# A change to a kernel

A Trainium2 kernel in raw Bass. Each change is traced through the code before it is run; then its result is given, and at the end why.

## The inputs

From the reference program:

~~~python
D_MODEL = 1024
BATCH = 1
SEQ = 1024
DEPTH = 1
CHUNK = 64
Q_BLOCK = 128
EPS = 1e-6
NEG_INF = -1e30
MLA_HEADS = 4
MLA_NOPE = 128
MLA_ROPE = 64
MLA_V = 128
Q_LORA = 256
KV_LORA = 128
ROPE_THETA = 10000.0
RWKV_HEADS = 8
RWKV_HD = 64
RWKV_W = RWKV_HEADS * RWKV_HD
DECAY_LORA = 64
AAA_LORA = 64
GATE_LORA = 128
LNX_EPS = 64e-5
MLA_OUT = MLA_HEADS * MLA_V
MIX_W = MLA_OUT + RWKV_W
MLA_IN = Q_LORA + KV_LORA + MLA_ROPE
RWKV_IN = 3 * RWKV_W + DECAY_LORA + AAA_LORA + GATE_LORA
IN_COLS = MLA_IN + RWKV_IN
MEM_TOKENS = 256
XA_HEADS = 4
XA_HD = D_MODEL // XA_HEADS
PEER_HEADS = 8
N_KEYS = 128
N_EXPERTS = N_KEYS * N_KEYS
PEER_TOPK = 16
PEER_QDIM = 256
PEER_HALF = PEER_QDIM // 2
TOKEN_BLOCK = 128
kernel_name = "hybrid_mla_rwkv7_peer_block"
~~~

The reference program's inputs, by name, type and shape:

~~~text
x: float32 [1, 1024, 1024]
mem: float32 [1, 256, 1024]
positions: int32 [1, 1024]
norm_mix_g: float32 [1, 1024]
w_in: float32 [1, 1024, 2240]
shift_mu: float32 [1, 1792]
q_norm_g: float32 [1, 256]
kv_norm_g: float32 [1, 128]
w_uq: float32 [1, 256, 768]
w_ukv: float32 [1, 128, 1024]
rw_w0: float32 [1, 512]
rw_w_up: float32 [1, 64, 512]
rw_a0: float32 [1, 512]
rw_a_up: float32 [1, 64, 512]
rw_g_up: float32 [1, 128, 512]
rw_k_k: float32 [1, 512]
rw_k_a: float32 [1, 512]
rw_r_k: float32 [1, 8, 64]
rw_lnx_w: float32 [1, 512]
rw_lnx_b: float32 [1, 512]
w_out: float32 [1, 1024, 1024]
norm_xa_g: float32 [1, 1024]
norm_mem_g: float32 [1, 1024]
xa_wq: float32 [1, 1024, 1024]
xa_wk: float32 [1, 1024, 1024]
xa_wv: float32 [1, 1024, 1024]
xa_wo: float32 [1, 1024, 1024]
norm_ffn_g: float32 [1, 1024]
peer_wq: float32 [1, 1024, 2048]
peer_keys: float32 [1, 8, 2, 128, 128]
expert_u: float32 [1, 16384, 1024]
expert_v: float32 [1, 16384, 1024]
final_norm_g: float32 [1024]
~~~

## The kernel

This version passes the check below. Parts that the changes do not touch are left out, as marked.

~~~python
from contextlib import ExitStack
import concourse.bass as bass
import numpy as np
from concourse import mybir
F32 = mybir.dt.float32
F32R = mybir.dt.float32r
I32 = mybir.dt.int32
U32 = mybir.dt.uint32
ALU = mybir.AluOpType
ACT = mybir.ActivationFunctionType
AX = mybir.AxisListType
P = 128
D = 1024
T = 1024
# ... lines 15 to 19 left out
ROPE = 64
# ... lines 21 to 23 left out
PAIRS = 4
CH = 64
# ... lines 26 to 40 left out
class Stage:
# ... lines 42 to 45 left out
    def __exit__(self, *e):
        done = self.stack.__exit__(*e)
# ... lines 48 to 51 left out
    def sb(self, name, shape, dt=F32):
        return self.stack.enter_context(self.nc.sbuf_tensor(f"{self.name}_{name}", shape, dt))
    def psum(self, name, shape, dt=F32):
        return self.stack.enter_context(self.nc.psum_tensor(f"{self.name}_{name}", shape, dt))
    def sem(self, name):
        self.sems.append(self.nc.alloc_semaphore(f"{self.name}_{name}"))
        return self.sems[-1]
    def block(self):
        return self.stack.enter_context(self.nc.Block())
def col(consts, name, i=0, rows=P):
# ... lines 62 to 66 left out
def build_constants(nc, consts, cols_d):
    with Stage(nc, "const") as st:
        loaded, made = st.sem("loaded"), st.sem("made")
# ... lines 70 to 75 left out
        def _(pool):
            nc.gpsimd.memset(consts["ones"][:, :], 1.0)
            nc.gpsimd.memset(consts["eps"][:, 0:1], EPS)
            nc.gpsimd.memset(consts["eps"][:, 1:2], LNX_EPS).then_inc(made, 1)
            nc.gpsimd.memset(consts["ident"][:, :], 0.0).then_inc(made, 1)
            pool.wait_ge(made, 2)
            nc.gpsimd.affine_select(out=consts["ident"][:, :], in_=consts["ident"][:, :], compare_op=ALU.not_equal,
                                    fill=1.0, base=0, pattern=[[-1, P]], channel_multiplier=1).then_inc(made, 1)
            bd = consts["headones"]
            nc.gpsimd.memset(bd[:, :], 1.0).then_inc(made, 1)
            pool.wait_ge(made, 4)
            nc.gpsimd.memset(bd[0:64, 64:128], 0.0).then_inc(made, 1)
            nc.gpsimd.memset(bd[64:128, 0:64], 0.0).then_inc(made, 1)
            rot = consts["rot"]
            nc.gpsimd.memset(rot[:, :], 0.0).then_inc(made, 1)
            pool.wait_ge(made, 7)
            nc.gpsimd.affine_select(out=rot[:, 0:32], in_=rot[:, 0:32], compare_op=ALU.not_equal, fill=-1.0,
# ... lines 93 to 111 stand in the diff
                nc.gpsimd.memset(m4[0:64, i, 64:128], 0.0).then_inc(made, 1)
                n += 1
            nc.gpsimd.affine_select(out=low[:, :], in_=low[:, :], compare_op=ALU.is_ge, fill=0.0, base=-1,
                                    pattern=[[-1, P]], channel_multiplier=1).then_inc(made, 1)
            n += 1
            pool.wait_ge(made, n)
            nc.gpsimd.memset(low[64:128, 0:64], 0.0).then_inc(made, 1)
            n += 1
            pool.wait_ge(made, n)
            for l in range(6):
                b = 1 << l
                v = lv[:, l, :].rearrange("p (j y) -> p j y", y=2 * b)
                nc.gpsimd.memset(v[:, :, b:2 * b], 0.0).then_inc(made, 1)
                n += 1
                pool.wait_ge(made, n)
                nc.gpsimd.affine_select(out=v[:, :, 0:b], in_=v[:, :, 0:b], compare_op=ALU.is_ge, fill=0.0,
                                        base=-b, pattern=[[-2 * b, P // (2 * b)], [0, b]],
                                        channel_multiplier=1).then_inc(made, 1)
                n += 1
                pool.wait_ge(made, n)
                nc.gpsimd.affine_select(out=v[:, :, 0:b], in_=v[:, :, 0:b], compare_op=ALU.is_ge, fill=0.0,
                                        base=2 * b - 1, pattern=[[2 * b, P // (2 * b)], [0, b]],
# ... lines 134 to 145 stand in the diff
    halves = [(a, min(HALF, width - a)) for a in range(0, width, HALF)]
    with Stage(nc, name) as st:
        sq = st.sb("sq", [P, 2, width])
        std = st.sb("std", [P, width])
        sums = [st.psum(f"sums{i}", [P, HALF]) for i in range(len(halves))]
# ... lines 151 to 154 left out
        def _(sp):
            if load is not None:
                for kc in range(KC):
                    sp.dma_start(src[:, kc, :], load[kc]).then_inc(loaded, 16)
        @block.scalar
        def _(act):
            for kc in range(KC):
# ... lines 162 to 165 left out
                nc.scalar.activation(sq[:, kc % 2, :], src[:, kc, :], ACT.Square).then_inc(sq_ready, 1)
# ... lines 167 to 175 left out
                    last = nc.tensor.matmul(sums[i][:, 0:w], consts["ones"][:, :], sq[:, kc % 2, a:a + w],
                                            start=(kc == 0), stop=(kc == KC - 1))
# ... lines 178 to 188 left out
class SplitInput:
    def __init__(self, nc, st, consts, src, gain=None, high=None, low=None, rstd=None):
        self.nc, self.consts, self.src, self.gain = nc, consts, src, gain
        self.high = st.sb("high", [P, KC, T], F32R) if high is None else high
        self.low = st.sb("low", [P, KC, T], F32R) if low is None else low
# ... lines 194 to 203 left out
    def part(self, kc):
        return self.scaled[:, kc % 2, :] if self.gain else self.src[:, kc, :]
    def highs(self, act, loaded=None):
        for kc in range(KC):
# ... lines 208 to 211 left out
            self.nc.scalar.activation(self.high[:, kc, :], self.part(kc), ACT.Copy).then_inc(self.high_ready, 1)
# ... lines 213 to 221 left out
    def add_squares(self, pool):
        for m in range(KC // 2):
# ... lines 224 to 226 left out
            self.nc.gpsimd.tensor_tensor(self.acc[:, m % 2, :], self.sq[:, 0, :], self.sq[:, 1, :],
                                         ALU.add).then_inc(self.sq_added, 1)
# ... lines 229 to 231 left out
            last = self.nc.tensor.matmul(self.sums[:, h, :], self.consts["ones"][:, :],
                                         self.acc[:, m % 2, h * HALF:(h + 1) * HALF],
                                         start=(m == 0), stop=(m == KC // 2 - 1))
# ... lines 235 to 257 left out
class Projection:
# ... lines 259 to 280 left out
    def high(self, act, i, k):
        act.wait_ge(self.w_ready[i], k)
        self.nc.scalar.activation(self.wh[i][:, :], self.raw[i][:, :], ACT.Copy).then_inc(self.w_high, 1)
    def low(self, dve, i, tile):
# ... lines 285 to 293 left out
    def highs(self, act, after=None):
# ... lines 295 to 300 left out
    def first_lows(self, dve, loaded=None):
        dve.nop().then_inc(self.taken, 2)
# ... lines 303 to 318 left out
    def products(self, pe, after=None):
# ... lines 320 to 347 left out
def project_in_stage(nc, consts, x_d, xT, weights, feats_d):
    with Stage(nc, "pin") as st:
# ... lines 350 to 382 left out
        def _(dve):
# ... lines 384 to 388 left out
            def take(i, tile):
                nc.vector.tensor_tensor(raw[i][:, 1:T + 1], proj.product(i), x.rstd[:, :], ALU.mult
                                        ).then_inc(proj.taken, 1)
                at = bass.ds(tile + mu0, 1) if not isinstance(tile, int) else slice(tile + mu0, tile + mu0 + 1)
# ... lines 393 to 444 left out
                nc.tensor.matmul(rot_ps[:, h, :], consts["rot"][:, :], kr[:, h * HALF:(h + 1) * HALF],
                                 start=True, stop=True).then_inc(rot_ready, 1)
# ... lines 447 to 449 left out
                    last = nc.tensor.matmul(sums[:, (f // 2) * 2 + h, :], consts["ones"][:, :],
                                            sq[:, f, h * HALF:(h + 1) * HALF], start=(f != 1), stop=(f != 0))
# ... lines 452 to 474 left out
            nc.vector.tensor_scalar(ang[:, :], ang[:, :], col(consts, "inv", 0, ROPE), None, ALU.mult)
# ... lines 476 to 491 left out
def mla_stage(nc, consts, feats, cos, sin, krope, mix, w_q, w_kv, gates_d):
# ... lines 493 to 496 left out
    before = [sum(groups[:i]) for i in range(NT + 1)]
    with Stage(nc, "mla") as st:
# ... lines 499 to 533 left out
        def _(pe):
            def scores(h, i):
                pe.wait_ge(x_taken, h * takes + (1 + (3 if i == 0 else 3 + i)))
                dst = x[(i + 1) % 2]
# ... lines 538 to 577 left out
                    last = nc.tensor.matmul(x[0][:, a, :], consts["rot"][:, :], qraw[:, a * HALF:(a + 1) * HALF],
                                            start=True, stop=True)
# ... lines 580 to 597 left out
        def _(act):
# ... lines 599 to 604 left out
            nc.scalar.activation(rsum[:, 0:1], consts["ones"][:, 0:1], ACT.Copy).then_inc(x_taken, 1)
            nc.scalar.activation(rsum[:, 1:2], consts["ones"][:, 0:1], ACT.Copy).then_inc(pt_taken, 2)
            with act.Fori(0, MLA_HEADS) as h:
                act.wait_ge(x_full, h * fills + 1)
                act.wait_ge(rope_done, h + 1)
                nc.scalar.activation(qraw[:, :], x[0][0:ROPE, :, :].rearrange("p a b -> p (a b)"),
                                     ACT.Copy).then_inc(x_taken, 1)
                act.wait_ge(x_full, h * fills + 2)
                nc.scalar.activation(qn[:, :], x[1][:, :, :].rearrange("p a b -> p (a b)"),
                                     ACT.Copy).then_inc(x_taken, 1)
                act.wait_ge(x_full, h * fills + 4)
                nc.scalar.activation(kn[:, :], x[1][:, :, :].rearrange("p a b -> p (a b)"),
                                     ACT.Copy).then_inc(x_taken, 1)
                act.wait_ge(x_full, h * fills + 5)
                act.wait_ge(po_taken, h * NT + 2)
                nc.scalar.activation(v[:, :, :].rearrange("p a b -> p (a b)"),
                                     x[0][:, :, :].rearrange("p a b -> p (a b)"), ACT.Copy).then_inc(x_taken, 1)
                exps(h, 0)
                for i in range(NT):
                    for g in range(groups[i]):
# ... lines 625 to 629 left out
                        nc.scalar.activation(prT[i % 2][:, 4 * g:4 * g + m, :], pt[n % 2][:, 0:m, :],
                                             ACT.Copy).then_inc(pt_taken, 1)
# ... lines 632 to 634 left out
        def _(dve):
# ... lines 636 to 657 left out
            with dve.Fori(0, MLA_HEADS) as h:
# ... lines 659 to 664 left out
                nc.vector.tensor_tensor(qr[:, :], qr[:, :], qrot[:, :], ALU.add).then_inc(rope_done, 1)
# ... lines 666 to 673 left out
def rwkv_stage(nc, consts, feats_d, w_up_d, a_up_d, g_up_d, mix):
    decay = float(np.exp(-0.5))
    W = PAIRS * P
    with Stage(nc, "rwkv") as st:
# ... lines 678 to 681 left out
        def tile4(name, n=1):
            return st.sb(name, [P, PAIRS * n, P])
        sgw, al, gate, cum, prev, rem = (tile4(x) for x in ("sgw", "al", "gate", "cum", "prev", "rem"))
        w_t, w_inv, w_prev, w_rem = (tile4(x) for x in ("w_t", "w_inv", "w_prev", "w_rem"))
        kkr, sqk, nrm, kap, b, ta, k2 = (tile4(x) for x in ("kkr", "sqk", "nrm", "kap", "b", "ta", "k2"))
        ktrt = st.sb("ktrt", [P, PAIRS, 2, P])
# ... lines 688 to 700 stand in the diff
        state = [tile4(f"state{c}") for c in range(2)]
        ysb, yc, sqy, std = (tile4(x) for x in ("ysb", "yc", "sqy", "std"))
        bank = [st.psum(f"bank{i}", [P, PAIRS, P]) for i in range(8)]
        rt_keep = tile4("rt_keep")
        per_tile = {}
        def sem(name, n):
            per_tile[name] = (st.sem(name), n)
            return name
        for name, n in (("loaded", 64), ("pre", 2), ("biased", 2), ("gated", 1), ("sig", 2), ("cums", 1), ("kk", 1),
# ... lines 710 to 721 stand in the diff
        def flat(x):
# ... lines 723 to 730 stand in the diff
            def wait(self, name, k):
                s, n = per_tile[name]
                self.eng.wait_ge(s, self.t * n + (self.ahead * n + k))
            def tokens(self):
                if isinstance(self.t, int):
                    return slice((self.t + self.ahead) * P, (self.t + self.ahead + 1) * P)
# ... lines 737 to 748 left out
        def _(sp):
# ... lines 750 to 756 left out
            sp.dma_start(w_up[:, :], w_up_d).then_inc(w_loaded, 16)
            sp.dma_start(a_up[:, :], a_up_d).then_inc(w_loaded, 16)
            sp.dma_start(g_up[:, :], g_up_d).then_inc(w_loaded, 16)
            load(slice(0, P), None)
            with sp.Fori(0, NT - 1) as t:
                start = sp.snap(t * P + P)
                Tile(sp, t).wait("bonus", 1)
                load(bass.ds(start, P), Tile(sp, t))
        @block.tensor
        def _(pe):
# ... lines 767 to 782 left out
                    inc(nc.tensor.matmul(flat(bank[6]), consts["headones"][:, :], flat(sqk), start=True, stop=True),
                        "norms")
            def matrices(w, before):
# ... lines 786 to 796 left out
                        last = nc.tensor.transpose(bank[6 + n % 2][:, f, :], src(f), consts["ident"][:, :])
# ... lines 798 to 800 left out
                        inc(nc.tensor.matmul(flat(bank[0]), consts["headones"][:, :], flat(ysb), start=True,
                                             stop=True), "mean")
                if before:
                    before.wait("sqy", 1)
                    inc(nc.tensor.matmul(flat(bank[1]), consts["headones"][:, :], flat(sqy), start=True, stop=True),
                        "var")
                w.wait("khbh", 1)
                for h in range(2 * PAIRS):
                    f, rows = h // 2, slice(64 * (h % 2), 64 * (h % 2) + 64)
                    if h >= 4:
# ... lines 811 to 824 stand in the diff
                    before.wait("std", 1)
                inc(nc.tensor.matmul(flat(bank[1]), consts["headones"][:, :], flat(rk), start=True, stop=True),
                    "bonus_mm")
                w.wait("masked", 8)
                for h in range(2 * PAIRS):
                    last = nc.tensor.matmul(bank[3][:, h // 2, 64 * (h % 2):64 * (h % 2) + 64], gm[:, h, 0, :],
# ... lines 831 to 849 stand in the diff
                        inc(last, "gate_mm")
# ... lines 851 to 874 stand in the diff
                    for f in range(PAIRS):
                        last = nc.tensor.matmul(bank[c][:, f, :],
                                                nu[rows, 0, 2 * f:2 * f + 2, :].rearrange("p h c -> p (h c)"),
                                                br_t[rows, f, :], start=True, stop=True)
                    inc(last, "at_mm")
                    for f in range(PAIRS):
                        nc.tensor.matmul(bank[2 + c][:, f, :], kr_t[rows, f, :], v_t[rows, f, :],
                                         start=True, stop=False)
                        last = nc.tensor.matmul(bank[2 + c][:, f, :], br_t[rows, f, :],
                                                nu[rows, 1, 2 * f:2 * f + 2, :].rearrange("p h c -> p (h c)"),
                                                start=False, stop=True)
# ... lines 886 to 898 stand in the diff
                    w.wait("state", c + 1)
                    for f in range(PAIRS):
                        last = nc.tensor.matmul(bank[5][:, f, c * CH:(c + 1) * CH], state[c][:, f, :],
                                                q1[:, f, c * CH:(c + 1) * CH], start=False, stop=(c == 1),
                                                skip_group_check=True)
                    if c == 1:
                        inc(last, "y_mm")
                    w.wait("at", c + 1)
# ... lines 907 to 912 left out
            pe.wait_ge(w_loaded, 48)
# ... lines 914 to 916 left out
            inc(nc.tensor.matmul(flat(bank[0]), consts["headones"][:, :], flat(ysb), start=True, stop=True), "mean")
            w.wait("sqy", 1)
            inc(nc.tensor.matmul(flat(bank[1]), consts["headones"][:, :], flat(sqy), start=True, stop=True), "var")
        @block.scalar
        def _(act):
            def prepare(w, step, before):
# ... lines 923 to 933 left out
                if step == 3:
# ... lines 935 to 937 left out
                    if before:
                        before.wait("diag", 2)
# ... lines 940 to 947 left out
            def norm_std(w):
                w.wait("var", 1)
                w.wait("copied", 2)
                inc(nc.scalar.activation(flat(std), flat(bank[1]), ACT.Sqrt, bias=consts["eps"][:, 1:2],
                                         scale=1.0 / CH), "std")
            def matrices(w, before):
                for n, dst in enumerate((rhsU[:, :, 0:64], kr_t, br_t, v_t)):
                    w.wait("trans", n + 1)
                    src = bank[6 + n % 2]
# ... lines 957 to 964 left out
                    norm_std(before)
                    before.wait("q1", 1)
                inc(nc.scalar.activation(rt_keep[:, :, :], ktrt[:, :, 1, :], ACT.Copy), "kept")
                w.wait("ux", 1)
                inc(nc.scalar.activation(rhsU[:, :, 64:128], flat(bank[3]).rearrange("p (h c) -> p h c", c=64),
# ... lines 970 to 980 stand in the diff
                    if l == 2:
                        prepare_next(0)
# ... lines 983 to 989 stand in the diff
                prepare_next(5)
                w.wait("y_mm", 1)
                inc(nc.scalar.activation(flat(ysb), flat(bank[5]), ACT.Copy), "y")
            each_tile(act, prepare, matrices, solve)
            norm_squares(Tile(act, NT - 1))
            norm_std(Tile(act, NT - 1))
        @block.gpsimd
        def _(pool):
# ... lines 998 to 1008 left out
            def norm(w):
# ... lines 1010 to 1014 left out
                w.wait("normed", 2)
                inc(nc.gpsimd.tensor_tensor(yc[:, :, :], yc[:, :, :], cols_over(consts, "lnb", PAIRS, P), ALU.add),
                    "normed")
                w.wait("normed", 3)
                inc(nc.gpsimd.tensor_tensor(flat(yc), flat(yc), flat(bonus_kept), ALU.add), "normed")
# ... lines 1020 to 1041 stand in the diff
                w.wait("bonus", 1)
                inc(nc.gpsimd.tensor_tensor(bonus_kept[:, :, :], bonus[:, :, :], over_heads(consts["ones"][:, :]),
                                            ALU.mult), "copied")
                w.wait("gate", 1)
                inc(nc.gpsimd.tensor_tensor(gate_kept[:, :, :], gate[:, :, :], over_heads(consts["ones"][:, :]),
# ... lines 1047 to 1056 stand in the diff
                for c in range(2):
                    end = w_t[:, :, c * CH + CH - 1:c * CH + CH].broadcast_to([P, PAIRS, P])
                    inc(nc.gpsimd.tensor_tensor(diag[c][:, :, :], over_heads(consts["ident"][:, :]), end, ALU.mult),
                        "diag")
                if before:
# ... lines 1062 to 1072 left out
        def _(dve):
# ... lines 1074 to 1110 left out
                    inc(nc.vector.tensor_tensor(ktrt[:, :, 1, :], rkv[:, 0:4, :], w_t[:, :, :], ALU.mult), "ktrt")
# ... lines 1112 to 1119 left out
            def center(w):
                w.wait("mean", 1)
                w.wait("y", 1)
                w.wait("copied", 2)
                inc(nc.vector.scalar_tensor_tensor(out=flat(yc), in0=flat(bank[0]), scalar=-1.0 / CH, in1=flat(ysb),
                                                   op0=ALU.mult, op1=ALU.add), "yc")
            def invert_std(w, half):
                w.wait("std", 1)
                part = std[:, half * 2:half * 2 + 2, :]
                inc(nc.vector.reciprocal(part, part), "rstd")
            def matrices(w, before):
                if before:
# ... lines 1132 to 1168 stand in the diff
                for c in range(2):
                    w.wait("at_mm", c + 1)
                    nc.vector.tensor_tensor(at[c][:, :, :], bank[c][:, :, :], over_heads(consts["headones"][:, :]),
                                            ALU.mult)
                    w.wait("e_mm", c + 1)
                    nc.vector.tensor_tensor(es[c][:, :, :], bank[2 + c][:, :, :], over_heads(consts["headones"][:, :]),
                                            ALU.mult)
                    dve.drain()
                    w.wait("diag", c + 1)
                    inc(nc.vector.tensor_tensor(flat(at[c]), flat(at[c]), flat(diag[c]), ALU.add), "at")
# ... lines 1179 to 1189 left out
def residual_stage(nc, consts, name, weights, acts, src, dst, load=None):
    with Stage(nc, name) as st:
# ... lines 1192 to 1196 left out
        def _(sp):
            proj.first_loads(sp)
            if load is not None:
                sp.dma_start(src[:, :, :], load.rearrange("k p t -> p k t")).then_inc(loaded, 16)
# ... lines 1201 to 1209 left out
        def _(dve):
# ... lines 1211 to 1213 left out
            def take(i, tile):
                at = bass.ds(tile, 1) if not isinstance(tile, int) else slice(tile, tile + 1)
                nc.vector.tensor_tensor(dst[:, at, :].rearrange("p a t -> p (a t)"),
                                        src[:, at, :].rearrange("p a t -> p (a t)"), proj.product(i),
                                        ALU.add).then_inc(proj.taken, 1)
            proj.takes(dve, take)
def queries_stage(nc, consts, h, weights, q):
    with Stage(nc, "xq") as st:
# ... lines 1222 to 1239 left out
        def _(dve):
            proj.first_lows(dve)
            def take(i, tile):
                at = bass.ds(tile, 1) if not isinstance(tile, int) else slice(tile, tile + 1)
# ... lines 1244 to 1246 left out
def memory_stage(nc, memn, w_k, w_v, k, v):
    hd = D // XH
    with Stage(nc, "kv") as st:
# ... lines 1250 to 1263 left out
        def _(pe):
            for h in range(XH):
                for kind in range(2):
# ... lines 1267 to 1270 left out
                    for a in range(2):
                        part = slice(a * P, (a + 1) * P)
# ... lines 1273 to 1279 left out
        def _(act):
            for h in range(XH):
                for kind, dst in enumerate((k, v)):
                    n = 2 * h + kind
                    act.wait_ge(mm_done, n + 1)
                    nc.scalar.activation(dst[:, h, :], ps[n % 4][:, :], ACT.Copy).then_inc(taken, 1)
def cross_attention_stage(nc, consts, qo, k, v):
    hd = D // XH
    scale = float(hd ** -0.5)
    with Stage(nc, "xa") as st:
# ... lines 1290 to 1301 left out
        def at(i, n=1):
# ... lines 1303 to 1308 left out
        def _(pool):
            nc.gpsimd.tensor_copy(q[:, :, :], qo[:, 0:2, :]).then_inc(q_in, 1)
            nc.gpsimd.tensor_copy(vh[:, :, :].rearrange("p m c -> p (m c)"), v[:, 0, :]).then_inc(v_in, 1)
            with pool.Fori(0, XH - 1) as h:
                pool.wait_ge(s_full, h * 2 + 2)
                nc.gpsimd.tensor_copy(q[:, :, :], qo[:, at(h * 2 + 2, 2), :]).then_inc(q_in, 1)
                pool.wait_ge(po_full, h * 4 + 4)
                nc.gpsimd.tensor_copy(vh[:, :, :].rearrange("p m c -> p (m c)"),
                                      v[:, at(h + 1), :].rearrange("p a c -> p (a c)")).then_inc(v_in, 1)
# ... lines 1318 to 1356 left out
        def _(act):
# ... lines 1358 to 1363 left out
            def transposed(h, s):
                for m in range(2):
                    act.wait_ge(pt_full, h * 4 + (2 * s + m + 1))
                    act.wait_ge(po_taken, h * 4 + (2 * s + 2))
                    nc.scalar.activation(prT[:, m, :], pt[m][:, :, :].rearrange("p a b -> p (a b)"),
                                         ACT.Copy).then_inc(pt_taken, 1)
# ... lines 1370 to 1411 left out
PASSES = ((0, 1, 2), (3, 4, 5))
# ... lines 1413 to 1420 left out
GROUP = 2
HOME_ROWS = 4
WT = 2 * PH
FIRST_UNIT = 3
# ... lines 1425 to 1428 left out
def unit_pieces():
    at, slot = {}, FIRST_UNIT
# ... lines 1431 to 1438 left out
def peer_stage(nc, consts, h, high, low, rstd, w_query, keys_d, expert_u, expert_uv, fin_row, scores_d, hidden_d, gates_d, h_d,
# ... lines 1440 to 1446 left out
    with Stage(nc, "peer") as st:
# ... lines 1448 to 1477 left out
            early_rows = low_home["rows"] + [home.enter_context(nc.sbuf_tensor(f"peer_rows{i}", [P, 2 * D], F32))
                                             for i in range(HOME_ROWS, RING_IN)]
# ... lines 1480 to 1509 left out
        done = [raw[0], raw[1], hid[0], hid[1]]
# ... lines 1511 to 1513 left out
        def pair(i):
# ... lines 1515 to 1537 left out
        def rows(p):
# ... lines 1539 to 1713 left out
                    last = nc.tensor.matmul(ps[2][:, a, :], consts["ones"][:, :],
                                            sq_sum[:, m % 2, a * HALF:(a + 1) * HALF],
                                            start=(m == 0), stop=(m == KC // 2 - 1))
# ... lines 1717 to 1811 left out
        def _(act):
# ... lines 1813 to 1844 left out
            def row_gelu(slot):
                if slot in gelu_at:
                    g = gelu_at[slot]
                    part = slice(GROUP * g, GROUP * g + GROUP)
# ... lines 1849 to 1865 left out
            def squares(p):
# ... lines 1867 to 1875 left out
                part = slice(first, first + len(PASSES[p]))
# ... lines 1877 to 1933 left out
        def _(dve):
# ... lines 1935 to 1953 left out
            def take(j):
# ... lines 1955 to 1957 left out
                nc.vector.tensor_tensor(q[j % 2][:, :], pair(j % 2), rstd[:, :], ALU.mult).then_inc(w_taken, 1)
            def choose(n, piece):
# ... lines 1960 to 2002 left out
                if piece == 5:
# ... lines 2004 to 2017 left out
                    else:
                        nc.vector.tensor_scalar(idx[:, n, :], flat_e[:, :], float(T), tok[:, tile:tile + 1], ALU.mult,
                                                ALU.add).then_inc(idx_ready, 1)
# ... lines 2021 to 2032 left out
            def row_sums(slot):
# ... lines 2034 to 2036 left out
                part = slice(GROUP * g, GROUP * g + GROUP)
# ... lines 2038 to 2040 left out
                for p in range(GROUP * g, GROUP * g + GROUP):
                    dve.drain()
                    nc.vector.scalar_tensor_tensor(out=acc[tile][:, :], in0=rows(p)[0][:, D:2 * D],
                                                   scalar=pre[:, p:p + 1], in1=acc[tile][:, :], op0=ALU.mult,
                                                   op1=ALU.add).then_inc(row_used, 1)
# ... lines 2046 to 2061 left out
            def others(p):
                for i in range(len(PASSES[p])):
# ... lines 2064 to 2066 left out
                    nc.vector.tensor_copy(done[i][:, HALF:D], ps[(p * len(PASSES[0]) + i) % 4][:, 1, :]).then_inc(other_out, 1)
            def normalize(p):
                first = p * len(PASSES[0])
                part = std[:, first:first + len(PASSES[p])]
                dve.wait_ge(rooted, p + 1)
                nc.vector.reciprocal(part, part).then_inc(inverted, 1)
# ... lines 2073 to 2091 left out
            nc.vector.tensor_copy(identr[:, :], consts["ident"][:, :])
# ... lines 2093 to 2142 left out
def build(nc, a, out):
    with ExitStack() as ctx:
        def sb(name, shape, dt=F32):
            return ctx.enter_context(nc.sbuf_tensor(name, shape, dt))
        consts = {"cols": sb("cols", [P, NCOLS]), "ones": sb("ones", [P, P]), "eps": sb("eps", [P, 2]),
                  "ident": sb("ident", [P, P])}
        rstd = sb("rstd", [P, T])
# ... lines 2150 to 2156 stand in the diff
        scores_d = nc.dram_tensor("scores_d", (NT * PH, P, 2, NK), F32).ap()
        h_d = nc.dram_tensor("h_d", (KC, P, T), F32).ap()
        hidden_d = nc.dram_tensor("hidden_d", (NK, P, T), F32).ap()
        gates_d = nc.dram_tensor("gates_d", (NK, P, T), F32).ap()
        build_constants(nc, consts, a["cols"])
# ... lines 2162 to 2184 left out
        low = deep.enter_context(nc.sbuf_tensor("low", [P, KC, T], F32R))
        deep.close()
        with ExitStack() as home:
            rows = [home.enter_context(nc.sbuf_tensor(f"rows{i}", [P, 2 * D], F32)) for i in range(HOME_ROWS)]
        low_home = {"rows": rows, "rest": [sb(f"rest{p}", [P, KC, HALF]) for p in range(2)]}
        high_home = {"rows": [sb(f"late_rows{i}", [P, 2 * D]) for i in range(RING_OUT)],
                     "in": [sb(f"late_in{i}", [P, 2 * D]) for i in range(2)]}
        peer_stage(nc, consts, lower, high, low, rstd, a["peer_wq"], a["peer_keys"], a["expert_u"], a["expert_uv"], a["fin_row"], scores_d,
                   hidden_d, gates_d, h_d, out, low_home, high_home)
def layout(inputs):
    def blocks(w, n):
        k = w.shape[0] // P
        return np.ascontiguousarray(w.reshape(k, P, w.shape[1] // n, n).transpose(2, 1, 0, 3))
    def tiles(w):
        return blocks(w, P).reshape(-1, P, KC * P)
    def vec(name, rows=P):
# ... lines 2201 to 2223 left out
    half = np.float32(10000.0) ** (-np.arange(0, ROPE, 2, dtype=np.float32) / np.float32(ROPE))
# ... lines 2225 to 2252 left out
~~~

## The check

Each version is built for the chip and then run in the instruction-level simulator with its race detector on. The run must end, and the outputs must be finite and agree with the reference within bounds. A version can fail by a data race, a semaphore race, a deadlock, NaN or inf, wrong values, a read of memory that it has not written, or a refusal by the build. The simulator fills memory that was never written with NaN and refuses most reads of bytes that still belong to an earlier tile.

## Change 1, to the kernel above

~~~diff
--- before.py
+++ after.py
@@ -93,19 +93,17 @@
                                     base=-32, pattern=[[-1, 32]], channel_multiplier=1)
             nc.gpsimd.affine_select(out=rot[:, 32:64], in_=rot[:, 32:64], compare_op=ALU.not_equal, fill=1.0,
                                     base=0, pattern=[[-1, 32]], channel_multiplier=1).then_inc(made, 1)
-            m4 = consts["mask4"]
-            nc.gpsimd.memset(m4[:, 0:2, :], 1.0)
-            nc.gpsimd.memset(m4[:, 3, :], 1.0).then_inc(made, 1)
+            m4 = consts["gram_masks"]
+            nc.gpsimd.memset(m4[:, :, :], 1.0).then_inc(made, 1)
             lv = consts["level"]
             nc.gpsimd.memset(lv[:, :, :], 1.0).then_inc(made, 1)
             low = consts["lower"]
             nc.gpsimd.memset(low[:, :], 1.0).then_inc(made, 1)
-            nc.gpsimd.memset(m4[:, 2, :], 0.0).then_inc(made, 1)
-            n = 12
-            for i in (0, 1, 3):
+            n = 11
+            for i in range(3):
                 pool.wait_ge(made, n)
                 nc.gpsimd.affine_select(out=m4[:, i, :], in_=m4[:, i, :], compare_op=ALU.is_ge, fill=0.0,
-                                        base=-1 if i % 2 == 0 else 0, pattern=[[1, P]],
+                                        base=0 if i else -1, pattern=[[1, P]],
                                         channel_multiplier=-1).then_inc(made, 1)
                 n += 1
                 pool.wait_ge(made, n)
@@ -134,12 +132,9 @@
                                         channel_multiplier=-1).then_inc(made, 1)
                 n += 1
                 pool.wait_ge(made, n)
-            v = m4[:, 2, :].rearrange("p (j y) -> p j y", y=2)[:, :, 1]
-            nc.gpsimd.affine_select(out=v, in_=v, compare_op=ALU.not_equal, fill=1.0, base=0,
-                                    pattern=[[-2, 64]], channel_multiplier=1).then_inc(made, 1)
             sm = consts["scanmask"]
             nc.gpsimd.memset(sm[:, :], 1.0).then_inc(made, 1)
-            n += 2
+            n += 1
             pool.wait_ge(made, n)
             nc.gpsimd.memset(sm[:, :].rearrange("p (c t) -> p c t", t=CH)[:, :, 0:1], 0.0).then_inc(made, 1)
 def norm_stage(nc, consts, name, src, gain, dst, width, load=None):
@@ -688,13 +683,13 @@
         kh, bh, krm, brm, rk, bonus = (tile4(x) for x in ("kh", "bh", "krm", "brm", "rk", "bonus"))
         rhsU = st.sb("rhsU", [P, 2 * PAIRS, P])
         kr_t, br_t, v_t = (tile4(x) for x in ("kr_t", "br_t", "v_t"))
-        gm = st.sb("gm", [P, 2 * PAIRS, 4, P])
-        lb = [tile4(f"lb{e}") for e in range(2)]
-        xi = [tile4(f"xi{e}") for e in range(2)]
-        yi = [tile4(f"yi{e}") for e in range(2)]
-        level_t = st.sb("level_t", [P, 6, P])
+        gm = st.sb("gm", [P, 2 * PAIRS, 3, P])
+        def blocks4(name):
+            return st.sb(name, [P, PAIRS, CH])
+        lb, xi, yi, pe_s = ([blocks4(f"{x}{e}") for e in range(2)] for x in ("lb", "xi", "yi", "pe_s"))
+        level, level_t = st.sb("level", [P, 6, CH]), st.sb("level_t", [P, 6, CH])
+        unit, lower = st.sb("unit", [P, CH]), st.sb("lower", [P, CH])
         bonus_kept, gate_kept = tile4("bonus_kept"), tile4("gate_kept")
-        pe_s = [tile4(f"pe_s{e}") for e in range(2)]
         nu = st.sb("nu", [P, 2, 2 * PAIRS, 64])
         at, diag, es = ([tile4(f"{x}{c}") for c in range(2)] for x in ("at", "diag", "es"))
         q1 = tile4("q1")
@@ -710,12 +705,13 @@
                         ("sqk", 1), ("norms", 1), ("sqrt", 1), ("k2", 1), ("exps", 4), ("ktrt", 1), ("khbh", 1),
                         ("rem", 1), ("rk", 2), ("kept", 1), ("gate_mm", 1), ("gate", 1), ("bonus_mm", 1), ("bonus", 1),
                         ("trans", 4), ("trans_taken", 4), ("gram", 8), ("masked", 8), ("lb_mm", 2), ("lb", 2),
-                        ("ux", 1), ("ux_taken", 1), ("preset", 2), ("copied", 2), ("inv", 12), ("inv_t", 10), ("p_mm", 10), ("p_taken", 10),
-                        ("z_mm", 10), ("u_mm", 2), ("nu", 2), ("at_mm", 2), ("e_mm", 2), ("diag", 2), ("at", 2),
+                        ("ux", 1), ("ux_taken", 1), ("preset", 4), ("copied", 2), ("inv", 12), ("inv_t", 10), ("p_mm", 5), ("p_taken", 10),
+                        ("z_mm", 9), ("u_mm", 1), ("nu", 2), ("at_mm", 2), ("e_mm", 2), ("diag", 2), ("at", 2),
                         ("q_mm", 1), ("q1", 1), ("chain", 2), ("state", 2), ("y_mm", 1), ("y", 1), ("mean", 1),
                         ("yc", 1), ("sqy", 1), ("var", 1), ("std", 1), ("rstd", 2), ("normed", 4), ("done", 1)):
             sem(name, n)
-        w_loaded, masks_made, blocks_seen = (st.sem(x) for x in ("w_loaded", "masks_made", "blocks_seen"))
+        w_loaded, masks_made, blocks_seen, operands_seen = (st.sem(x) for x in (
+            "w_loaded", "masks_made", "blocks_seen", "operands_seen"))
         block = st.block()
         def inc(ins, name, n=1):
             return ins.then_inc(per_tile[name][0], n)
@@ -723,8 +719,15 @@
             return x[:, :, :].rearrange("p a b -> p (a b)")
         def over_heads(c):
             return c.unsqueeze(1).broadcast_to([P, PAIRS, P])
+        def over_blocks(c):
+            return c.unsqueeze(1).broadcast_to([P, PAIRS, CH])
         def where(masks, l):
-            return over_heads(masks[:, l, :]).bitcast(U32)
+            return over_blocks(masks[:, l, :]).bitcast(U32)
+        def in_bank(e, low=0):
+            return bank[e][:, low:low + 2, :].rearrange("p a (g c) -> p (a g) c", c=CH)
+        def chunk(c):
+            return slice(CH * c, CH * c + CH)
+        ROUNDS = (((0, 0), (1, 1)), ((0, 1), (1, 0)))
         class Tile:
             def __init__(self, eng, t, ahead=0):
                 self.eng, self.t, self.ahead = eng, t, ahead
@@ -811,14 +814,19 @@
                         w.wait("masked", h - 3)
                     nc.tensor.matmul(bank[2 + h % 4][:, 0:2, :], kh[rows, f, :], ktrt[rows, f, :, :],
                                      start=True, stop=True)
-                    inc(nc.tensor.matmul(bank[2 + h % 4][:, 2:4, :], bh[rows, f, :], ktrt[rows, f, :, :],
+                    inc(nc.tensor.matmul(bank[2 + h % 4][:, 2, :], bh[rows, f, :], ktrt[rows, f, 1, :],
                                          start=True, stop=True), "gram")
                 for e in range(2):
-                    rows = slice(64 * e, 64 * e + 64)
                     w.wait("trans_taken", 3 + e)
+                pe.nop().then_inc(operands_seen, 1)
+                for turned in range(2):
                     for f in range(PAIRS):
-                        last = nc.tensor.matmul(bank[6 + e][:, f, :], ktrt[rows, f, 0, :], bh[rows, f, :],
-                                                start=True, stop=True)
+                        for c in range(2):
+                            for e in range(2):
+                                rows = slice(64 * e, 64 * e + 64)
+                                x, y = ktrt[rows, f, 0, chunk(c)], bh[rows, f, chunk(c)]
+                                last = nc.tensor.matmul(in_bank(6 + e, 2 * turned)[chunk(c), f, :], y if turned else x,
+                                                        x if turned else y, start=True, stop=True)
                     inc(last, "lb_mm")
                 w.wait("rk", 2)
                 if before:
@@ -831,19 +839,23 @@
                                             flat(v_t)[:, h * 64:(h + 1) * 64], start=True, stop=True)
                 inc(last, "ux")
             def solve(w, prepare_next):
+                def blocks(dst, x, y):
+                    pe.nop().then_inc(operands_seen, 1)
+                    for pair in ROUNDS:
+                        for f in range(PAIRS):
+                            for e, c in pair:
+                                rows = chunk(c)
+                                last = nc.tensor.matmul(in_bank(dst + e)[rows, f, :], x[e][rows, f, :], y[e][rows, f, :],
+                                                        start=True, stop=True)
+                    return last
                 for l in range(1, 6):
-                    for e in range(2):
-                        if l == 1:
-                            w.wait("lb", e + 1)
-                        if l == 1 and e == 1:
-                            w.wait("bonus", 1)
-                        w.wait("inv", 2 * (l - 1) + e + 1)
-                        for f in range(PAIRS):
-                            last = nc.tensor.matmul(bank[e][:, f, :], lb[e][:, f, :], xi[e][:, f, :],
-                                                    start=True, stop=True)
-                        inc(last, "p_mm")
                     if l == 1:
-                        w.wait("inv_t", 1)
+                        w.wait("lb", 2)
+                        w.wait("bonus", 1)
+                    w.wait("inv", 2 * l)
+                    inc(blocks(0, lb, xi), "p_mm")
+                    if l == 1:
+                        w.wait("inv_t", 2)
                         for f in range(PAIRS):
                             last = nc.tensor.matmul(bank[6][:, f, :], g_up[:, f * P:(f + 1) * P], gd[:, :],
                                                     start=True, stop=True)
@@ -851,24 +863,22 @@
                         w.wait("ux_taken", 1)
                     elif l > 2:
                         prepare_next(l - 1)
-                    for e in range(2):
-                        w.wait("p_taken", 2 * (l - 1) + e + 1)
-                        w.wait("inv_t", 2 * (l - 1) + e + 1)
-                        for f in range(PAIRS):
-                            last = nc.tensor.matmul(bank[2 + e][:, f, :], yi[e][:, f, :], pe_s[e][:, f, :],
-                                                    start=True, stop=True)
-                            if l < 5:
-                                last = nc.tensor.matmul(bank[4 + e][:, f, :], pe_s[e][:, f, :], yi[e][:, f, :],
-                                                        start=True, stop=True)
-                        inc(last, "z_mm")
+                    w.wait("p_taken", 2 * l)
+                    w.wait("inv_t", 2 * l)
+                    inc(blocks(2, yi, pe_s), "z_mm")
+                    if l < 5:
+                        inc(blocks(4, pe_s, yi), "z_mm")
                     if l == 2:
                         prepare_next(1)
-                for e in range(2):
-                    w.wait("inv", 10 + e + 1)
+                w.wait("inv", 12)
+                pe.nop().then_inc(operands_seen, 1)
+                for pair in ROUNDS:
                     for f in range(PAIRS):
-                        last = nc.tensor.matmul(bank[e][:, f, :], xi[e][:, f, :], rhsU[:, 2 * f + e, :],
-                                                start=True, stop=True)
-                    inc(last, "u_mm")
+                        for e, c in pair:
+                            rows = chunk(c)
+                            last = nc.tensor.matmul(bank[e][rows, f, :], xi[e][rows, f, :], rhsU[rows, 2 * f + e, :],
+                                                    start=True, stop=True)
+                inc(last, "u_mm")
                 w.wait("nu", 2)
                 for c in range(2):
                     rows = slice(64 * c, 64 * c + 64)
@@ -886,13 +896,13 @@
                     inc(last, "e_mm")
                 for h in range(2 * PAIRS):
                     f, rows = h // 2, slice(64 * (h % 2), 64 * (h % 2) + 64)
-                    last = nc.tensor.matmul(bank[4][rows, f, :], nu[:, 0, h, :], gm[:, h, 3, :], start=True, stop=True)
+                    last = nc.tensor.matmul(bank[4][rows, f, :], nu[:, 0, h, :], gm[:, h, 2, :], start=True, stop=True)
                 inc(last, "q_mm")
                 for h in range(2 * PAIRS):
                     f, rows = h // 2, slice(64 * (h % 2), 64 * (h % 2) + 64)
                     nc.tensor.matmul(bank[5][rows, f, :], flat(v_t)[:, h * 64:(h + 1) * 64], gm[:, h, 1, :],
                                      start=(h < 2), stop=False, skip_group_check=True)
-                    nc.tensor.matmul(bank[5][rows, f, :], nu[:, 1, h, :], gm[:, h, 3, :],
+                    nc.tensor.matmul(bank[5][rows, f, :], nu[:, 1, h, :], gm[:, h, 2, :],
                                      start=False, stop=False, skip_group_check=True)
                 w.wait("q1", 1)
                 for c in range(2):
@@ -970,11 +980,11 @@
                                          ACT.Copy), "ux_taken")
             def solve(w, prepare_next):
                 for l in range(1, 6):
+                    w.wait("p_mm", l)
+                    if l >= 2:
+                        w.wait("z_mm", 2 * l - 2)
                     for e in range(2):
-                        w.wait("p_mm", 2 * (l - 1) + e + 1)
-                        if l >= 2:
-                            w.wait("z_mm", 2 * (l - 2) + e + 1)
-                        inc(nc.scalar.activation(flat(pe_s[e]), flat(bank[e]), ACT.Copy), "p_taken")
+                        inc(nc.scalar.activation(pe_s[e][:, :, :], in_bank(e), ACT.Copy), "p_taken")
                     if l == 1:
                         w.wait("gate_mm", 1)
                         inc(nc.scalar.activation(flat(gate), flat(bank[6]), ACT.Copy), "gate")
@@ -983,7 +993,7 @@
                     if l > 1:
                         prepare_next(l - 1)
                 for e in range(2):
-                    w.wait("u_mm", e + 1)
+                    w.wait("u_mm", 1)
                     inc(nc.scalar.activation(nu[:, :, :, :].rearrange("p w (f e) c -> p e f w c", e=2)[:, e],
                                              bank[e][:, :, :].rearrange("p f (w c) -> p f w c", w=2),
                                              ACT.Copy), "nu")
@@ -1020,22 +1030,29 @@
                 w.wait("normed", 4)
                 inc(nc.gpsimd.tensor_tensor(mix[:, 4:8, w.tokens()], yc[:, :, :], gate_kept[:, :, :], ALU.mult), "done")
             def make_masks():
-                nc.gpsimd.memset(level_t[:, :, :], 1.0).then_inc(masks_made, 1)
-                pool.wait_ge(masks_made, 1)
-                n = 1
-                for l in range(1, 6):
+                ones, n = consts["ones"], 0
+                def made(ins):
+                    nonlocal n
+                    n += 1
+                    ins.then_inc(masks_made, 1)
+                    pool.wait_ge(masks_made, n)
+                for c in range(2):
+                    rows = chunk(c)
+                    made(nc.gpsimd.tensor_tensor(level[rows, :, :], consts["level"][rows, :, rows],
+                                                 ones[rows, 0:CH].unsqueeze(1).broadcast_to([CH, 6, CH]), ALU.mult))
+                    for dst, src in ((lower, consts["lower"]), (unit, consts["ident"])):
+                        made(nc.gpsimd.tensor_tensor(dst[rows, :], src[rows, rows], ones[rows, 0:CH], ALU.mult))
+                made(nc.gpsimd.memset(level_t[:, :, :], 1.0))
+                for l in range(6):
                     b = 1 << l
-                    v = level_t[:, l, :].rearrange("p (j y) -> p j y", y=2 * b)
-                    nc.gpsimd.memset(v[:, :, 0:b], 0.0).then_inc(masks_made, 1)
-                    nc.gpsimd.affine_select(out=v[:, :, b:2 * b], in_=v[:, :, b:2 * b], compare_op=ALU.is_ge, fill=0.0,
-                                            base=0, pattern=[[-2 * b, P // (2 * b)], [0, b]],
-                                            channel_multiplier=1).then_inc(masks_made, 1)
-                    n += 2
-                    pool.wait_ge(masks_made, n)
-                    nc.gpsimd.affine_select(out=v[:, :, b:2 * b], in_=v[:, :, b:2 * b], compare_op=ALU.is_ge, fill=0.0,
-                                            base=b - 1, pattern=[[2 * b, P // (2 * b)], [0, b]],
-                                            channel_multiplier=-1).then_inc(masks_made, 1)
-                    n += 1
+                    for c in range(2):
+                        v = level_t[chunk(c), l, :].rearrange("p (j y) -> p j y", y=2 * b)
+                        made(nc.gpsimd.memset(v[:, :, 0:b], 0.0))
+                        for base, step in ((0, -1), (b - 1, 1)):
+                            made(nc.gpsimd.affine_select(out=v[:, :, b:2 * b], in_=v[:, :, b:2 * b], fill=0.0,
+                                                         compare_op=ALU.is_ge, base=base,
+                                                         pattern=[[2 * step * b, CH // (2 * b)], [0, b]],
+                                                         channel_multiplier=-step))
             def keep(w, before):
                 if before:
                     before.wait("done", 1)
@@ -1047,10 +1064,10 @@
                                             ALU.mult), "copied")
             def matrices(w, before):
                 if before:
-                    before.wait("u_mm", 2)
-                for e in range(2):
-                    inc(nc.gpsimd.tensor_tensor(yi[e][:, :, :], over_heads(consts["ident"][:, :]),
-                                                over_heads(consts["ident"][:, :]), ALU.mult), "preset")
+                    before.wait("u_mm", 1)
+                for x in xi + yi:
+                    inc(nc.gpsimd.tensor_tensor(x[:, :, :], over_blocks(unit[:, :]), over_blocks(unit[:, :]), ALU.mult),
+                        "preset")
                 if before:
                     before.wait("at", 2)
                 w.wait("exps", 4)
@@ -1132,37 +1149,34 @@
                     center(before)
                 for h in range(2 * PAIRS):
                     w.wait("gram", h + 1)
-                    inc(nc.vector.tensor_tensor(gm[:, h, :, :], bank[2 + h % 4][:, :, :], consts["mask4"][:, :, :],
+                    inc(nc.vector.tensor_tensor(gm[:, h, :, :], bank[2 + h % 4][:, 0:3, :], consts["gram_masks"][:, :, :],
                                                 ALU.mult), "masked")
                 dve.drain()
-                gv = gm[:, :, :, :].rearrange("p (f e) w c -> p f e w c", e=2)
+                w.wait("lb_mm", 2)
                 for e in range(2):
-                    w.wait("lb_mm", e + 1)
-                    inc(nc.vector.tensor_tensor(lb[e][:, :, :], bank[6 + e][:, :, :], over_heads(consts["lower"][:, :]),
-                                                ALU.mult), "lb")
-                    inc(nc.vector.tensor_tensor(xi[e][:, :, :], gv[:, :, e, 2, :], over_heads(consts["ident"][:, :]),
-                                                ALU.add), "inv")
+                    inc(nc.vector.tensor_tensor(lb[e][:, :, :], in_bank(6 + e), over_blocks(lower[:, :]), ALU.mult), "lb")
+                w.wait("preset", 4)
+                dve.nop().then_inc(blocks_seen, 1)
+                for e in range(2):
+                    inc(nc.vector.copy_predicated(xi[e][:, :, :], where(level_t, 0), in_bank(6 + e, 2)), "inv")
                 w.wait("bonus_mm", 1)
                 inc(nc.vector.tensor_tensor(bonus[:, :, :], bank[1][:, :, :], rkv[:, 8:12, :], ALU.mult), "bonus")
                 for e in range(2):
-                    w.wait("preset", e + 1)
-                    dve.nop().then_inc(blocks_seen, 1)
-                    inc(nc.vector.copy_predicated(yi[e][:, :, :], where(consts["level"], 0), bank[6 + e][:, :, :]),
-                        "inv_t")
+                    inc(nc.vector.copy_predicated(yi[e][:, :, :], where(level, 0), in_bank(6 + e)), "inv_t")
                 if before:
-                    for half in range(2):
-                        invert_std(before, half)
+                    for part in range(2):
+                        invert_std(before, part)
                 dve.drain()
             def solve(w, prepare_next):
-                dve.wait_ge(masks_made, 16)
+                dve.wait_ge(masks_made, 43)
                 for l in range(1, 6):
-                    for e in range(2):
-                        w.wait("z_mm", 2 * (l - 1) + e + 1)
+                    for n, (dst, masks, src, done) in enumerate(((xi, level_t, 2, "inv"), (yi, level, 4, "inv_t"))):
+                        if l == 5 and n:
+                            continue
+                        w.wait("z_mm", 2 * l - 1 + n)
                         dve.nop().then_inc(blocks_seen, 1)
-                        inc(nc.vector.copy_predicated(xi[e][:, :, :], where(level_t, l), bank[2 + e][:, :, :]), "inv")
-                        if l < 5:
-                            inc(nc.vector.copy_predicated(yi[e][:, :, :], where(consts["level"], l),
-                                                          bank[4 + e][:, :, :]), "inv_t")
+                        for e in range(2):
+                            inc(nc.vector.copy_predicated(dst[e][:, :, :], where(masks, l), in_bank(src + e)), done)
                     if l > 1:
                         prepare_next(l - 1)
                     dve.drain()
@@ -2150,7 +2164,7 @@
         deep = ctx.enter_context(ExitStack())
         lower = deep.enter_context(nc.sbuf_tensor("act_lower", [P, KC, T], F32))
         front = ctx.enter_context(ExitStack())
-        for name, shape in (("headones", [P, P]), ("rot", [ROPE, P]), ("mask4", [P, 4, P]), ("level", [P, 6, P]),
+        for name, shape in (("headones", [P, P]), ("rot", [ROPE, P]), ("gram_masks", [P, 3, P]), ("level", [P, 6, P]),
                             ("lower", [P, P]), ("scanmask", [P, 4 * P])):
             consts[name] = front.enter_context(nc.sbuf_tensor(name, shape, F32))
         feats_d = nc.dram_tensor("feats_d", (NF, P, T), F32).ap()
~~~

### Trace

1. The hunks in order.
- Constants: `mask4` [P,4,P] becomes `gram_masks` [P,3,P]; `made` counts start at 11; the stride-2 select goes; `n += 1`.
- Buffers: `gm` has 3 slots; `lb, xi, yi, pe_s` are [P,4,64]; `level_t` is narrowed to [P,6,64]; new `level, unit, lower`.
- Counts per tile: `preset` 4, `p_mm` 5, `z_mm` 9, `u_mm` 1; new `operands_seen`; helpers `in_bank`, `chunk`, `ROUNDS`.
- PE `matrices`: narrower gram matmul; 64x64 blocks into banks 6, 7.
- PE `solve`: `blocks` into banks 0 to 5; `gm` slot 3 becomes 2.
- ACT: new waits and `in_bank` copies.
- Pool: `make_masks` rewritten; the preset covers `xi + yi`.
- DVE: `xi` now comes from `copy_predicated` with `level_t[:, 0]`; `masks_made` wait 43.
- `build`: the rename.

2. Counts of `made`. Seven increments up to `rot`, one on the second select (8), then m4, lv, low: 11, equal to `n = 11`. The tail loses one increment and `n += 2` becomes `n += 1`. Bases are -1, 0, 0, as old slots 0, 1, 3 had. The counts agree.

3. Counts of `masks_made`. Per c: one `level` product, `lower`, `unit`: 3, so 6. The `level_t` memset is 7. Then 6 levels x 2 chunks x 3 = 36, total 43, matching `dve.wait_ge(masks_made, 43)`. Every Pool step waits on its own increment, so the chain is ordered inside Pool. No deadlock arises here.

4. Per-tile counts.
- `p_mm`: one per l, 5.
- `z_mm`: 2 for l=1..4, 1 for l=5, total 9. DVE waits `2*l-1+n`: 1,2 at l=1; 7,8 at l=4; 9 at l=5. ACT waits `2*l-2`: 2 at l=2, 8 at l=5, the second product of l-1, which is the last reader of `pe_s`.
- `inv`: 2 + 10 = 12. `inv_t`: 2 + 8 = 10; PE waits `2*l`, 10 at l=5.
- `lb_mm` 2, `preset` 4, `u_mm` 1, `p_taken` 10.
All totals match the table.

5. Where the masks are first read. The old code's DVE `matrices` read only `consts[...]` masks, built in an earlier stage. `level_t` was read only in `solve`, behind `dve.wait_ge(masks_made, 16)`. The new `matrices` reads three Pool-made buffers: `over_blocks(lower[:, :])`, `where(level_t, 0)` and `where(level, 0)`. The wait on 43 still stands at the head of `solve`, which follows `matrices` for tile 0 (`each_tile(act, prepare, matrices, solve)` gives that argument order; its body is left out). Does another wait cover these reads?

6. The `lower` read. `nc.vector.tensor_tensor(lb[e], in_bank(6 + e), over_blocks(lower[:, :]), ...)` is preceded by `w.wait("gram", ...)`, `dve.drain()` and `w.wait("lb_mm", 2)`. `w.wait("preset", 4)` comes after it. `gram` and `lb_mm` come from PE, whose waits include `khbh`, `masked`, `trans_taken`. `lower` is written by Pool as increments 2 and 5. An order needs a chain from Pool's second `lower` write, or from a later Pool instruction, into PE or DVE. The call of `make_masks` and Pool's `prepare` are left out. The printed lines hold no such chain: if `make_masks` runs before Pool's first `prepare` and that feeds `khbh`, the order exists; the old separate wait in `solve`, with `preset` already awaited in old `matrices`, points to the call lying after Pool's `matrices`, since otherwise that wait was needless.

7. Test of that inference against `unit`. Pool `matrices` now reads `unit` for the preset of tile 0, and `unit` is written only in `make_masks`. With the call after `matrices`, the preset of tile 0 reads unwritten `unit`, on the same engine, before the write. The diff moves no call. One detail weakens step 6: the old `make_masks` ended with a select on `level_t` and no wait after it, so the old wait on 16 may have been written for that select even with the call first, although the awaited `preset` already covered it. The old wait therefore does not locate the call, and step 6's inference is withdrawn. With the call first, `made` ends on `pool.wait_ge(masks_made, 43)`, all presets issue after it, and `w.wait("preset", 4)` orders the `level_t` and `level` reads. That leaves `lower` dependent on a Pool-to-PE chain that is not printed.

8. PSUM writes in `lb_mm`. The inner loop alternates e: rows 0:64 into bank 6, rows 64:128 into bank 7. Row tile e always targets bank 6+e; c picks partitions 0:64 or 64:128. The Trainium skill, "PSUM — Partial Sum Buffer", states that different row tiles must not write one bank at the same time, while column tiles may. Each bank has a single row tile here. Columns 0:256 and 256:512 are single matmuls with `start=True`; cleared bits leave data alone. DVE waits for 2 before touching either bank, so no read overlaps the turned writes.

9. PSUM writes in `blocks`. Operand rows and output partitions are both `chunk(c)`. Round 0: (e0,c0) bank dst, partitions 0:64; (e1,c1) bank dst+1, partitions 64:128. Round 1: (e0,c1) bank dst, partitions 64:128; (e1,c0) bank dst+1, partitions 0:64. Each bank thus takes two row tiles with no wait between rounds: the last but one matmul of round 0 writes bank dst from row tile 0, and two instructions later row tile 64 writes it. The quadrants differ (0,1 against 2,3). The same page measures the collision for one bank and quadrant, and finds other engine pairs clean across quadrants. The passing code's `bank[c]` matmuls keep one row tile per bank. No quadrant is shared by two row tiles within a call; the vendor's wording is by whole bank, so a residual risk stays.

10. Across calls. Banks 6, 7: `trans_taken` 3, 4 precede the writes; the gate matmul into bank 6 waits `inv_t` 2, the last DVE reads. `blocks(0)` at l waits `inv` 2l, which follows `z_mm`, `p_taken` 2(l-1). `blocks(2)` follows `inv` 2l; `blocks(4)` follows `inv_t` 2l. `copy_predicated(xi)` at l follows `z_mm`, after `blocks(0)` read `xi`; `yi` waits for both products. Final `bank[e]` writes wait `inv` 12. Pool's preset of `xi` waits the earlier `u_mm`. These close.

11. Values. Gram bank slots 0:2 and 2 are written; DVE reads 0:3 only. Turned block is bh^T kt per chunk, selected by `level_t[0]`: for b=1, odd column y=2j+1, p-2j>=0 and 2j-p>=0 give p=2j, the entry that old mask slot 2 kept. For c=1 the selects use base 0 on partitions 64:128; this needs the channel index counted from the slice start, which the Trainium skill does not say. An absolute index would zero that half and spoil values. SBUF shrinks.

12. Weighing. Counts, shapes and bank reuse close. No fault is certain on the printed lines. Possible ones: the `lower` read ordered only through unprinted waits (race), two row tiles per bank in `blocks` (bank conflict), the select index on the upper chunk (values). The riskiest new accesses are the `level_t[:, 0]` read, closed by `w.wait("preset", 4)` behind the last `made` wait, and the block writes, kept apart by quadrant through `rows = chunk(c)`. The forecast is a pass, with a race the likeliest alternative.

Verdict before the run: it passes the check (chance of passing: 62 in 100).

### Result

The version passed the check. It also gave the right result on a Trainium2 chip.

## Why change 1 passed

A near version failed with a data race:

~~~text
PsumBankConflict: PSUM bank conflict (core 0): DVE READ(rwkv_bank6) and the earlier PE WRITE(rwkv_bank6) both use PSUM bank 6, partitions 0-31, and nothing orders them: the earlier instruction is PE instruction #1414 and engine DVE is only synchronized with PE instructions through #1401.
Prior Instruction I-1569 :  PE Matmult out=[dt.float32@rwkv_bank6_set+448:[[512, 64], [1, 64]]] in=[dt.float32@rwkv_ktrt_set+768:[[1024, 64], [1, 64]], dt.float32@rwkv_bh_set+384:[[512, 64], [1, 64]]] start_tensor_calc=True stop_tensor_calc=True tile_size=(64, 64) tile_position=(0, 0) 
[cut]
~~~

From that version to this one:

~~~diff
--- before.py
+++ after.py
@@ -1153,9 +1153,8 @@
                                                 ALU.mult), "masked")
                 dve.drain()
-                w.wait("lb_mm", 1)
+                w.wait("lb_mm", 2)
                 for e in range(2):
                     inc(nc.vector.tensor_tensor(lb[e][:, :, :], in_bank(6 + e), over_blocks(lower[:, :]), ALU.mult), "lb")
                 w.wait("preset", 4)
-                w.wait("lb_mm", 2)
                 dve.nop().then_inc(blocks_seen, 1)
                 for e in range(2):
~~~

The easiest place to break is banks 6 and 7 in `matrices`. PE fills both banks in two passes: `turned` 0 writes `in_bank(6 + e, 0)`, the first half of each bank's columns, and `turned` 1 writes the second half of the same banks. Each pass ends with `inc(last, "lb_mm")`. The DVE `lb` products need only the first half, so a wait on 1 looks enough by address.

The rule comes from the Trainium skill, "PSUM — Partial Sum Buffer": two engines on one bank and quadrant collide even on disjoint columns, so the guard goes by bank, not by address. `w.wait("lb_mm", 2)` ahead of the `lb` loop holds DVE off both banks until the last turned matmul completes; matmuls complete in program order.

The near version had `w.wait("lb_mm", 1)` there and the wait on 2 only after `w.wait("preset", 4)`. Its message names a DVE read of `rwkv_bank6` unordered with a PE write to partitions 0-31, #1414, with DVE synchronized only through #1401. The write I-1569 lands at `rwkv_bank6_set+448`, that is 256 + 3·64: the turned half, f=3, c=0. It is the 13th matmul of the turned pass, and 1401 + 13 = 1414, so #1401 ends the first pass. The read is the `lb[0]` product, the only DVE read of bank 6 between the two waits. The old code had one pass per bank, with one increment after it. The near version on a chip: not run.

The trace in hindsight. Step 8 decided it: "DVE waits for 2 before touching either bank, so no read overlaps the turned writes."

Step 6 was wrong to infer from "since otherwise that wait was needless" that the call lies after Pool's `matrices`: with the call first the awaited `preset` did cover the old final `level_t` select, and a needless wait does not locate the call; step 7 withdrew the inference. Step 9's "The passing code's `bank[c]` matmuls keep one row tile per bank" holds. The counts 11, 43 and 9 recount correctly.

Steps 5 to 7 rested on the left-out call of `make_masks`; step 11 left the select's channel index open. The right result settles that index on partitions 64:128; the race detector found no unordered `lower` read and accepted `ROUNDS`.

To carry over. When a change packs two matmul passes into different columns of one PSUM bank, check that the first reader on another engine waits for the count after the last pass into that bank and quadrant, not only the pass whose columns it reads.
